# A change to a kernel

A Trainium2 kernel in Tile. Each change is traced through the code before it is run; then its result is given, and at the end why.

## The inputs

From the reference program:

~~~python
D_MODEL = 1024
BATCH = 1
SEQ = 512
DEPTH = 2
HEAD_DIM = 64
MLA_HEADS = 6
MLA_NOPE = 64
MLA_ROPE = 32
MLA_V = 64
MLA_QK = MLA_NOPE + MLA_ROPE
Q_LORA = 256
KV_LORA = 128
SWA_HEADS = 6
SWA_KV_HEADS = 2
SWA_GROUP = SWA_HEADS // SWA_KV_HEADS
WINDOW = 128
SB_HEADS = 4
BLOCK = 128
NUM_BUCKETS = 32
MAX_DISTANCE = 128
D_FF = 2816
ROPE_THETA = 10000.0
EPS = 1e-6
MLA_WIDTH = MLA_HEADS * MLA_V
SWA_WIDTH = SWA_HEADS * HEAD_DIM
SB_WIDTH = SB_HEADS * HEAD_DIM
D_MIX = MLA_WIDTH + SWA_WIDTH + SB_WIDTH
IN_SIZES = (Q_LORA, KV_LORA, MLA_ROPE,
            SWA_HEADS * HEAD_DIM, SWA_KV_HEADS * HEAD_DIM, SWA_KV_HEADS * HEAD_DIM,
            3 * SB_HEADS * HEAD_DIM)
D_IN = Q_LORA + KV_LORA + MLA_ROPE + (SWA_HEADS + 2 * SWA_KV_HEADS) * HEAD_DIM + 3 * SB_HEADS * HEAD_DIM
GRID_W = 64
CTX_LEN = 256
D_MIX_2 = D_MODEL
ATT_W = D_MIX_2 // 2
N_HEADS = ATT_W // HEAD_DIM
N_KV_HEADS = 2
GQA_GROUP = N_HEADS // N_KV_HEADS
KV_W = N_KV_HEADS * HEAD_DIM
CONV_K = 31
def setup_inputs(seed=0):
    out = dict(first_inputs(seed))
    for name, value in second_inputs(seed + 1).items():
        if name != "x":
            out[name + "_2"] = value
    return out
def setup_inputs(seed=0):
    import zlib
    import numpy as np
    out = dict(_drawn_inputs(seed))
    spreads = {}
    factors = {'q_a_norm': 5.783,
     'mla_q_norm': 6.277,
     'mla_k_norm': 6.503,
     'swa_q_norm': 5.161,
     'swa_k_norm': 5.638,
     'sinks': 8.0,
     'ctx_2': 4.221,
     'b_ada_2': 5.412,
     'norm_g_2': 8.0,
     'attn_sink_2': 8.0,
     'conv_b_2': 8.0,
     'conv_ln_g_2': 8.0,
     'conv_ln_b_2': 8.0,
     'b_four_2': 8.0,
     'final_g_2': 2.735}
    for name, (base, spread) in spreads.items():
        noise = np.random.default_rng([zlib.crc32(name.encode()), seed]).standard_normal(out[name].shape)
        drawn = base * np.exp(spread * noise) if base else spread * noise
        out[name] = __import__('jax').numpy.asarray(drawn.astype(out[name].dtype))
    for name, factor in factors.items():
        out[name] = (out[name] * factor).astype(out[name].dtype)
    return out
~~~

## The kernel

This version passes the check below. Parts that the changes do not touch are left out, as marked.

~~~python
import math
from contextlib import ExitStack
import numpy as np
import concourse.bass as bass
import concourse.tile as tile
from concourse import mybir
from concourse._compat import with_exitstack
F32 = mybir.dt.float32
F32R = mybir.dt.float32r
BF16 = mybir.dt.bfloat16
I32 = mybir.dt.int32
AF = mybir.ActivationFunctionType
ALU = mybir.AluOpType
AX = mybir.AxisListType
PSUM = bass.MemoryType.PSUM
DRAM = bass.MemoryType.DRAM
L = 2
EPS = 1e-6
NEG = -1e30
SB = 10
NF = 22
WARM = (7, 8, 8)
TAGS = 'zbzb'
EARLY = ()
MIX = 'nb sp0 nb s0 s0 s0 sp1 s1 s1 na s1 na na na na na na s2 s2 la la s2 s3 s3 w0 p0 p0 p0 w0 s3 gs t0 t0 p1 w1 p1 w0 w0 t0 p2 p1 t0 w1 w1 t1 t0 t1 p2 t1 t1 p2 t1 w1 w2 w2 t2 t2 w2 w2 gw t2 t2 t2 gl'
BIAS_POOL = (4, 5)
BGF, BGD = 5, 3
LO_POOL = (2, 5)
PACEF = (5, 1)
PACEO = (5, 3)
FILL = (1, 0, 1, 0, 1, 0)
CV = (8, 8)
CTX_ORDER = (2, 3, -1, 1, 0)
CTX_CONV = 10
CTX_AT = 0
CTX_FILL = 1
CTX_FIRST = 8
GT = "bb"
CTX_AHEAD = 2
HALVES = ((0, 11), (11, 22))
LNEXP = "natural_log_exp_and_others"
SILU = "silu_and_others"
EXP = "exp_and_others"
SET_OF = ({AF.Ln: LNEXP, AF.Exp: LNEXP, AF.Silu: SILU, AF.Sin: SILU}, {AF.Ln: LNEXP, AF.Exp: EXP, AF.Tanh: EXP})
COLS, ROWS = {}, {}
def _reg(table, spec):
    o = 0
    for name, n in spec:
        table[name] = (o, n)
        o += n
    return o
NCOL = _reg(COLS, [
    ("b_mod", L * 72), ("norm_g", L * 24), ("qa", L * 2), ("kva", L), ("mq", L), ("mk", L),
    ("sq", L), ("sk", L), ("on", L * 8), ("b_ada", L * 24), ("ng2", L * 8), ("cvb", L * 2),
    ("lng", L * 2), ("lnb", L * 2), ("bf", L * 2), ("fg", 8), ("cvw", L * 62)])
NROW = _reg(ROWS, [
    ("sinks", L * 6), ("asink", L * 8), ("rel", 32 * 6), ("gq", L * 32), ("gk", L * 32),
    ("freq", 16)])
def bucket_starts():
    n = np.arange(1, 129).astype(np.float32)
    large = 16 + (np.log(n / np.float32(16)) / np.float32(math.log(8.0)) * np.float32(16)).astype(np.int32)
    large = np.minimum(large, 31)
    full = np.where(n < 16, n.astype(np.int32), large)
    return [float(n[np.argmax(full >= b)]) for b in range(1, 32)]
@with_exitstack
def body(ctx, tc, t, dbg):
    nc = tc.nc
    pool = lambda name, **kw: ctx.enter_context(tc.tile_pool(name=name, bufs=1, **kw))
# ... lines 69 to 74 left out
    def nm(s):
        uid[0] += 1
        return f"{s}_{uid[0]}"
    def bank(tag="b"):
        return pp.tile([128, 512], F32, tag=tag, bufs=4, name=nm(tag))
    def stg(n=512, dt=F32):
        return sp.tile([128, 512], dt, tag="s", bufs=SB, name=nm("s"))[:, 0:n]
    def four(s, tag="o", dt=F32):
        return op.tile([128, 1024], dt, tag=tag, bufs=3 if tag == "o" else 2, name=nm(s))
    def slot(i, dt=F32R, n=512):
        return ap_.tile([128, 512], dt, tag=f"a{i}", name=nm(f"a{i}"))[:, 0:n]
    def hslot(w, k, dt=F32R):
        return hp.tile([128, 512], dt, tag=f"h{w}{k}", name=nm(f"h{w}{k}"))
    def tiny(n):
        return cst.tile([128, 16], F32, tag="tiny", bufs=16, name=nm("tiny"))[:, 0:n]
    cur = {"block": 0, "set": None, "load": None, "ops": []}
    def order(after, before):
        tc.add_manual_dep(after, before.name, mybir.DependencyInfo(
            mybir.DependencyClass.NoSync, mybir.DependencyReason.DATA), reason="table set")
    def act(out, in_, func, want=None, **kw):
        want = want or SET_OF[cur["block"]].get(func)
        if want is None:
            return act_eng.activation(out, in_, func, **kw)
        if cur["set"] != want:
            ld = act_eng.preload_act_table_set(want)
            ld = getattr(ld, "ins", ld)
            for o in cur["ops"]:
                order(ld, o)
            cur.update(set=want, load=ld, ops=[])
        i = act_eng.activation(out, in_, func, **kw)
        i = getattr(i, "ins", i)
        order(i, cur["load"])
        cur["ops"].append(i)
        return i
    anchor = [None]
    def mark(i):
        anchor[0] = getattr(i, "ins", i)
    def behind(i):
        if anchor[0] is not None:
            order(i if isinstance(i, mybir.Instruction) else i.ins, anchor[0])
    def copy(out, in_, scale=1.0):
        return act_eng.activation(out, in_, AF.Copy, scale=scale)
    def tt(out, a, b, o, eng=None):
        return (eng or dve).tensor_tensor(out=out, in0=a, in1=b, op=o)
    def ts(out, a, s1, o1, s2=None, o2=None, eng=None):
        kw = {} if o2 is None else {"op1": o2}
        (eng or dve).tensor_scalar(out=out, in0=a, scalar1=s1, scalar2=s2, op0=o1, **kw)
    def stt(out, a, s, b, o0, o1, **kw):
        return dve.scalar_tensor_tensor(out=out, in0=a, scalar=s, in1=b, op0=o0, op1=o1, **kw)
    def f(x):
        return x.bitcast(F32)
    def split(hi, lo, src, scale=None, eng=None):
        if scale is None:
            copy(hi, src)
            tt(lo, src, f(hi), ALU.subtract, eng)
        else:
            copy(hi, src, scale)
            stt(lo, src, scale, f(hi), ALU.mult, ALU.subtract)
    def mm3(out, w, x, start, stop, **kw):
        (wh, wl), (xh, xl) = w, x
        pe.matmul(out, wh, xh, start=start, stop=False, **kw)
        pe.matmul(out, wh, xl, start=False, stop=False, **kw)
        lastmm[0] = pe.matmul(out, wl, xh, start=False, stop=stop, **kw)
    lastmm = [None]
    def warm(n):
        if lastmm[0] is None or not n:
            return
        a = getattr(lastmm[0], "ins", lastmm[0])
        ps = bank("z")
        for _ in range(n):
            i = pe.matmul(ps, identr, swm, start=True, stop=True)
            order(getattr(i, "ins", i), a)
    def cut(pair, *idx):
        return tuple(a[idx] for a in pair)
    def wload(src, parts, after=None, eng=dve):
        raw = wp.tile([128, 2048], F32, tag="raw", bufs=2, name=nm("raw"))
        n = parts[-1][1]
        ld = sync.dma_start(raw[:, 0:n], src)
        if after is not None:
            order(getattr(ld, "ins", ld), after)
        out = []
        for c0, c1 in parts:
            hi = wp.tile([128, 1024], F32R, tag="wh", bufs=3, name=nm("wh"))
            lo = wp.tile([128, 1024], F32R, tag="wl", bufs=3, name=nm("wl"))
            copy(hi[:, 0:c1 - c0], raw[:, c0:c1])
            tt(lo[:, 0:c1 - c0], raw[:, c0:c1], f(hi[:, 0:c1 - c0]), ALU.subtract, eng)
            out.append((hi, lo))
        return out
    def wjoin(srcs, n):
        out = [(wp.tile([128, 1024], F32R, tag="wh", bufs=3, name=nm("wh")),
                wp.tile([128, 1024], F32R, tag="wl", bufs=3, name=nm("wl")))
               for _ in range(-(-n * len(srcs) // 1024))]
        for i, src in enumerate(srcs):
            raw = wp.tile([128, 2048], F32, tag="raw", bufs=2, name=nm("raw"))
            sync.dma_start(raw[:, 0:n], src)
            a = i * n
            while a < (i + 1) * n:
                b = min(a // 1024 * 1024 + 1024, (i + 1) * n)
                hi, lo = cut(out[a // 1024], slice(None), slice(a % 1024, a % 1024 + b - a))
                split(hi, lo, raw[:, a - i * n:b - i * n], eng=gp)
                a = b
        return out
    def wload_slots(src, slots, eng):
        raw = wp.tile([128, 2048], F32, tag="raw", bufs=2, name=nm("raw"))
        sync.dma_start(raw, src)
        out = []
        for i in range(4):
            a = (slot(slots[2 * i]), slot(slots[2 * i + 1]))
            split(*a, raw[:, i * 512:(i + 1) * 512], eng=eng)
            out.append(a)
        return out
    cols = cst.tile([128, NCOL], F32, name="cols")
    sync.dma_start(cols, t["cols"])
    rows = cst.tile([128, NROW], F32, name="rows")
    sync.dma_start(rows, t["rows"].broadcast_to([128, NROW]))
    def col(name, i, n=1, p=128):
        o = COLS[name][0] + i
        return cols[0:p, o:o + n]
    def row(name, i, n):
        o = ROWS[name][0] + i
        return rows[:, o:o + n]
    nsinks = L * 14
    nrows = cst.tile([128, nsinks], F32, name="nrows")
    def nrow(name, i, n):
        o = ROWS[name][0] + i
        return nrows[:, o:o + n]
    def filled(name, n, v):
        a = cst.tile([128, n], F32, name=name)
        gp.memset(a, v)
        return a
    def rounded(name, a, n):
        r = cst.tile([128, n], F32R, name=name)
        gp.tensor_copy(r, a)
        return r
# ... lines 209 to 212 left out
    ident = cst.tile([128, 128], F32, name="ident")
# ... lines 214 to 227 left out
    swm = cst.tile([128, 512], F32R, name="swm")
    bef = cst.tile([128, 128], F32R, name="bef")
# ... lines 230 to 239 left out
    X = []
    for k in range(8):
        a = xp.tile([128, 512], F32, name=f"x{k}")
# ... lines 243 to 247 left out
    def load_c(name, tag):
        a = cst.tile([128, 1024], F32, tag="cbc", name=nm("c")) if tag == "cbc" else four("c")
        sync.dma_start(a, t[name].broadcast_to([128, 1024]))
        i = act(a, a, AF.Silu)
        behind(i)
        cs[name] = a
    modtiles = {}
    def modtile(l, j):
        if (l, j) not in modtiles:
            modtiles[l, j] = cst.tile([128, 8], F32, name=f"mod{l}_{j}")
        return modtiles[l, j]
    def mod_dots(src, pairs, tag="m"):
        raw = four("mraw", tag)
        sync.dma_start(raw, src)
        for n, (vec, dst) in enumerate(pairs):
            if n + 1 < len(pairs):
                o = sp.tile([128, 1024], BF16, tag="s", bufs=SB, name=nm("scr"))
            else:
                o = raw
            behind(stt(o, raw, 1.0, vec, ALU.mult, ALU.mult, accum_out=dst))
    load_c("c", "cbc")
    MOD = {}
    def mod1_gen(l, js):
        for j in js:
            r = modtile(l, j)
            for k in range(8):
                mod_dots(t["wmod"][l * 72 + j * 8 + k], [(cs["c"], r[:, k:k + 1])])
                if k == 7:
                    b = col("b_mod", l * 72 + j * 8, 8)
                    tt(r, r, b, ALU.add)
                    if j in (1, 4, 7):
                        stt(r, r, 1.0, col("norm_g", l * 24 + (j // 3) * 8, 8), ALU.add, ALU.mult)
                    elif j in (2, 8):
                        ts(r, r, 0.5, ALU.mult)
                    MOD[l, j] = r
                yield
    def mods_first(ks):
        if (0, 0) not in MOD:
            MOD[0, 0], MOD[0, 1] = modtile(0, 0), modtile(0, 1)
        sh, A = MOD[0, 0], MOD[0, 1]
        for k in ks:
            c = slice(k, k + 1)
            for j, r in enumerate((sh, A)):
                mod_dots(t["wmod"][j * 8 + k], [(cs["c"], r[:, c])], "om"[(2 * k + j) % 5 % 2])
                tt(r[:, c], r[:, c], col("b_mod", j * 8 + k), ALU.add)
            stt(A[:, c], A[:, c], 1.0, col("norm_g", k), ALU.add, ALU.mult)
    MOD2 = {}
    def mod2_gen(l):
        load_c("c2", "Vh")
        load_c("cc", "Vl")
        for j in range(3):
            vecs = ["c2"] if (l == 1 and j == 2) else ["c2", "cc"]
            rs = {v: cst.tile([128, 8], F32, name=f"ada{l}_{j}_{v}") for v in vecs}
            for k in range(8):
                mod_dots(t["wada"][l * 24 + j * 8 + k], [(cs[v], rs[v][:, k:k + 1]) for v in vecs])
                if k == 7:
                    for v in vecs:
                        tt(rs[v], rs[v], col("b_ada", l * 24 + j * 8, 8), ALU.add)
                        if j == 1:
                            stt(rs[v], rs[v], 1.0, col("ng2", l * 8, 8), ALU.add, ALU.mult)
                        MOD2[l, j, v] = rs[v]
                yield
    background = []
    def bg(n=1):
        for _ in range(n):
            while background:
                try:
                    next(background[0])
                    break
                except StopIteration:
                    background.pop(0)
    def run(gen):
        for _ in gen:
            pass
    def rsqrt(v, n):
        g = cst.tile([128, 16], I32, tag="tiny", bufs=16, name=nm("guess"))[:, 0:n]
        ts(g, v.bitcast(I32), 1, ALU.logical_shift_right)
        ts(g, g, -1.0, ALU.mult, 1597463007.0, ALU.add)
        y, z = g.bitcast(F32), tiny(n)
        for _ in range(3):
            stt(z, y, -0.5, y, ALU.mult, ALU.mult)
            tt(z, z, v, ALU.mult)
            stt(y, z, 1.5, y, ALU.add, ALU.mult)
        return y
    def rsqrt_ln(v, n):
        y, z = tiny(n), tiny(n)
        act(y, v, AF.Ln)
        act(y, y, AF.Exp, LNEXP, scale=-0.5)
        stt(z, y, -0.5, y, ALU.mult, ALU.mult)
        tt(z, z, v, ALU.mult)
        stt(y, z, 1.5, y, ALU.add, ALU.mult)
        return y
    def rsqrt_act(src, n, over):
        y, z, v = tiny(n), tiny(n), tiny(n)
        act(y, src, AF.Ln, scale=1.0 / over, bias=epsc)
        act(y, y, AF.Exp, LNEXP, scale=-0.5)
        ts(v, src, 1.0 / over, ALU.mult, EPS, ALU.add)
        stt(z, y, -0.5, y, ALU.mult, ALU.mult)
        tt(z, z, v, ALU.mult)
        stt(y, z, 1.5, y, ALU.add, ALU.mult)
        return y
    def colsum(tiles, n, fill=0):
        ps = bank("z")
        for m, a in enumerate(tiles):
            if m == len(tiles) - 1:
                warm(fill)
            for i in range(n // 128):
                lastmm[0] = pe.matmul(ps[:, i:i + 1], a[:, i * 128:(i + 1) * 128], one, start=m + i == 0,
                                      stop=True, skip_group_check=True)
        return ps[:, 0:n // 128]
    def squares(tiles, n, eng=gp):
        acc = None
        for i, a in enumerate(tiles):
            s = stg(n)
            act_eng.activation(s, a, AF.Square)
            if acc is None:
                acc = s
            elif i < len(tiles) - 1:
                tt(acc, acc, s, ALU.add, eng)
            else:
                return [acc, s]
        return [acc]
    def spread(cols_, n):
        pb = bank("z")[:, 0:n]
        for i in range(n // 128):
            lastmm[0] = pe.matmul(pb[:, i * 128:(i + 1) * 128], cols_[:, i:i + 1].to_broadcast([128, 128]),
                                  ident, start=True, stop=True)
        return pb
    def inv_rms(sq, n, over, ln=True, fill=(0, 0, 0)):
        if ln:
            r = rsqrt_act(colsum(sq, n, fill[0]), n // 128, over)
            warm(fill[1])
            r = spread(r, n)
            warm(fill[2])
            return r
        v = tiny(n // 128)
        ts(v, colsum(sq, n), 1.0 / over, ALU.mult, EPS, ALU.add)
        return spread(rsqrt(v, n // 128), n)
    def rms_cols(sq, n=512, over=1024, fill=0):
        return rsqrt_act(colsum(sq, n, fill), n // 128, over)
    def norm_mod(xs, n, A, sh, dst, sq=None, cols_=None):
        y = spread(cols_, n) if cols_ is not None else inv_rms(sq or squares(xs, n), n, 1024, fill=WARM)
        los = []
# ... lines 391 to 401 left out
    TH = (slice(0, 256), slice(256, 512))
    class Ending:
        def __init__(self, use):
            self.use = use
            self.done = None
        def early(self):
            self.acc = squares(X[0:6], 512)
        def half(self, c):
            sq = [a[:, c] for a in self.acc]
            for k in (6, 7):
                sq.append(stg(256))
                act_eng.activation(sq[-1], X[k][:, c], AF.Square)
            r = colsum(sq, 256)
            self.done = [lastmm[0]]
            y = spread(rsqrt_act(r, 2, 1024), 256)
            self.done.append(lastmm[0])
            self.use(y, c)
        def pace(self, d, i, at):
            if self.done and i == at[d]:
                a, b = (getattr(z, "ins", z) for z in (lastmm[0], self.done[d]))
                order(a, b)
    def modulated(A, sh):
        h = []
        def use(y, c):
            if not h:
                h.extend(h_tiles())
            los = []
            for k in range(8):
                u = stg(256)
                i = stt(u, X[k][:, c], A[:, k:k + 1], y, ALU.mult, ALU.mult)
                if k > 1:
                    order(getattr(i, "ins", i), los[k - 2])
                hi, lo = cut(h[k], slice(None), c)
                act_eng.activation(hi, u, AF.Identity, bias=sh[:, k:k + 1])
                if k in LO_POOL:
                    v = stg(256)
                    act_eng.activation(v, u, AF.Identity, bias=sh[:, k:k + 1])
                    tt(lo, v, f(hi), ALU.subtract, gp)
                else:
                    i = stt(lo, u, sh[:, k:k + 1], f(hi), ALU.add, ALU.subtract)
                los.append(getattr(i, "ins", i))
            mark(los[-1])
        return Ending(use), h
    def h_tiles():
        return [(hslot("h", k), hslot("l", k)) for k in range(8)]
    def gu_load(src, eng=dve):
        return [cut(a, slice(None), slice(i * 512, i * 512 + 512))
                for a in wload(src, [(0, 1024), (1024, 2048)], eng=eng) for i in range(2)]
    def ffn(l, gu, dn, js, ji, per_f, per_d, h=None, sq=None, first=(), side=None, ending=None):
        byhalf = h is not None
        if not byhalf:
            h = h_tiles()
            norm_mod(X, 512, MOD[l, js + 1], MOD[l, js], h, sq)
        def upd(d, ps, c=slice(None)):
            i = stt(X[d][:, c], ps, MOD[l, ji][:, d:d + 1], X[d][:, c], ALU.mult, ALU.add)
            mark(i)
        for half, (f0, f1) in enumerate(HALVES):
            acts = []
            for fi in range(f0, f1):
                w = first[fi] if fi < len(first) else gu_load(t[gu][l * NF + fi], gp if fi == 0 else dve)
                tag = "z" if fi == 2 and first else "b"
                pg, pu = bank(tag), bank(tag)
                for c in TH if byhalf and fi == 0 else (slice(0, 512),):
                    for k in range(8):
                        o = (k % 2) * 256
                        hk = cut(h[k], slice(None), c)
                        mm3(pg[:, c], cut(w[k // 2], slice(None), slice(o, o + 128)), hk, k == 0, k == 7)
                        mm3(pu[:, c], cut(w[k // 2], slice(None), slice(o + 128, o + 256)), hk, k == 0, k == 7)
                s = stg()
                act(s, pg, AF.Silu)
                mark(tt(s, s, pu, ALU.mult))
                i = fi - f0
                a = (slot(2 * i), slot(2 * i + 1))
                split(*a, s)
                acts.append(a)
                bg(per_f)
            n = f1 - f0
            for d in range(6 if half and ending else 8):
                w = wload(t[dn][l * 16 + half * 8 + d], [(0, 768), (768, n * 128)])
                ps = bank("z")
                for i in range(n):
                    j, c = (0, i * 128) if i < 6 else (1, (i - 6) * 128)
                    mm3(ps, cut(w[j], slice(None), slice(c, c + 128)), acts[i], i == 0, i == n - 1)
                if half and d >= CTX_AT and side:
                    side = None if next(side) else side
                upd(d, ps)
                bg(per_d)
        if ending:
            w = wjoin([t[dn][l * 16 + 14 + d] for d in range(2)], n * 128)
            ending.early()
            for c in TH:
                for d in range(2):
                    ps = bank()[:, 0:256]
                    for i in range(n):
                        o = (d * n + i) * 128
                        mm3(ps, cut(w[o // 1024], slice(None), slice(o % 1024, o % 1024 + 128)),
                            cut(acts[i], slice(None), c), i == 0, i == n - 1)
                        ending.pace(d, i, PACEF)
                    upd(6 + d, ps, c)
                ending.half(c)
    CT = cst.tile([128, 4, 16], F32, name="CT")
    ST = cst.tile([128, 4, 16], F32, name="ST")
    bias_d = dp.tile([3, 128, 1024], F32, name="bias_d")
    def positions():
# ... lines 506 to 509 left out
        pci = cst.tile([128, 4], I32, name="pci")
        sync.dma_start(pci, t["posc"])
        pc = cst.tile([128, 4], F32, name="pc")
# ... lines 513 to 543 left out
        return n
    def bias_gen():
        n = positions()
        accs = [four("bacc") for _ in range(3)]
        dl = stg(192).rearrange("p (b h) -> p b h", h=6)
        rel = row("rel", 0, 192).rearrange("p (b h) -> p b h", h=6)
        gp.tensor_copy(dl[:, 0], rel[:, 0])
        tt(dl[:, 1:32], rel[:, 1:32], rel[:, 0:31], ALU.subtract)
        nv = n.rearrange("p (n k) -> p n k", n=4)
        yield
        for b, thr in enumerate(bucket_starts()):
            g = stg()
            gv = g.rearrange("p (n k) -> p n k", n=4)
            ts(g, n, thr, ALU.is_ge)
            for p in range(3):
                av = accs[p].rearrange("p (i n k) -> p i n k", n=4, i=2)
                for i in range(2):
                    d = dl[:, b + 1, p * 2 + i:p * 2 + i + 1]
                    d0 = dl[:, 0, p * 2 + i:p * 2 + i + 1]
                    if p * 2 + i in BIAS_POOL:
                        if b == 0:
                            act_eng.activation(av[:, i], gv, AF.Identity, scale=d, bias=d0)
                        else:
                            m = stg()
                            copy(m, g, d)
                            tt(av[:, i], av[:, i], m.rearrange("p (n k) -> p n k", n=4), ALU.add, gp)
                    elif b == 0:
                        ts(av[:, i], gv, d, ALU.mult, dl[:, 0, p * 2 + i:p * 2 + i + 1], ALU.add)
                    else:
                        stt(av[:, i], gv, d, av[:, i], ALU.mult, ALU.add)
                yield
        for p in range(3):
            sync.dma_start(bias_d[p], accs[p])
        yield
    def proj_t(src, h, n, ntiles=2, tag="b", byhalf=False):
        wd = ntiles * 128
        w = wload(src, [(0, 4 * wd), (4 * wd, 8 * wd)])
        ps = [bank(tag)[:, 0:n] for _ in range(ntiles)]
        for th in TH if byhalf else (slice(0, n),):
            for k in range(8):
                for j in range(ntiles):
                    c = (k % 4) * wd + j * 128
                    mm3(ps[j][:, th], cut(w[k // 4], slice(None), slice(c, c + 128)),
                        cut(h[k], slice(None), th), k == 0, k == 7)
        return ps
    def proj_gen(src, h, n, done):
        w = wload(src, [(0, 1024), (1024, 2048)])
        ps = [bank()[:, 0:n] for _ in range(2)]
        for k in range(8):
            for j in range(2):
                c = (k % 4) * 256 + j * 128
                mm3(ps[j], cut(w[k // 4], slice(None), slice(c, c + 128)), h[k], k == 0, k == 7)
            if k % 2 and k < 7:
                yield
        done(ps)
        yield
    def proj_n(srcs, h, width, ntt):
        ps = [bank()[:, 0:width] for _ in range(ntt)]
        per = 8 // len(srcs)
        for s, src in enumerate(srcs):
            hf = per // 2
# ... lines 605 to 612 left out
    def headsum(dst, ps, nh, hd, scale=1.0):
        s = stg(nh * hd)
        act_eng.activation(s, ps, AF.Square, scale=scale)
        dve.tensor_reduce(out=dst, in_=s.rearrange("p (h d) -> p h d", h=nh), axis=AX.X, op=ALU.add)
    def bc(a, shape):
        while len(a.shape) < len(shape):
            a = a.unsqueeze(len(a.shape))
        return a.to_broadcast(shape)
    def vtile(p):
        v = tuple(vp.tile([128, 768], F32R, tag=f"V{g}{p}", name=nm(f"V{g}{p}")) for g in "hl")
        for a in v:
            gp.memset(f(a).rearrange("p (t x) -> p t x", x=192)[:, :, 64:128], 0.0)
        return tuple(a.rearrange("p (t x) -> p t x", x=192) for a in v)
    def v_evac(v, i, src, scale=None):
        sv = src.rearrange("p (j d) -> p j d", j=2)
        hi, lo = (a[:, i].rearrange("p (j d) -> p j d", d=64)[:, 0:3:2] for a in v)
        if scale is None:
            copy(hi, sv)
            tt(lo, sv, f(hi), ALU.subtract)
        else:
            copy(hi, sv, scale)
            stt(lo, sv, scale, f(hi), ALU.mult, ALU.subtract)
    def vhalf(v, i, r):
        return cut(v, slice(None), i, slice(r * 64, r * 64 + 128))
    def scale_rows(x, c):
        ts(x, x, c, ALU.mult, 0.0, ALU.add, eng=gp)
    def strict(a, o):
        gp.affine_select(out=a[:, o:o + 128], in_=a[:, o:o + 128], pattern=[[1, 128]],
                         compare_op=ALU.is_gt, fill=0.0, base=0, channel_multiplier=-1)
    def four_r(s):
        return four(s + "h", "o", F32R), four(s + "l", "m", F32R)
# ... lines 644 to 652 left out
        def store():
            big = four_r("sb")
            c = stg(512, F32R)
            return big, (c[:, 0:256], c[:, 256:512])
        def part(st, j, n):
            o = place[j][2]
            return cut(st[1], slice(None), slice(0, n)) if o is None else cut(st[0], slice(None), slice(o, o + n))
# ... lines 660 to 759 left out
    def latent_proj(l, g, w3, cq, ckv, skv, ekv, kper, v, qk):
        (wq, oq), (wkv, okv) = (((w3[o // 1024]), o % 1024) for o in (g * 640, g * 640 + 384))
        for hf in range(2):
            qkt = wp.tile([128, 1024], F32, tag="wh" if hf == 0 else "wl", bufs=3, name=nm("qk"))
# ... lines 764 to 808 left out
    def latent_turn(l, qk, slots):
        T = []
# ... lines 811 to 821 left out
    def latent_scores(q, k):
        big = wp.tile([128, 2048], F32, tag="raw", bufs=2, name=nm("E"))
        E = []
        for n in range(4):
            N = (n + 1) * 128
# ... lines 827 to 838 left out
    def latent_probs(E):
        big = four_r("pt")
        c = stg(512, F32R)
        P = []
# ... lines 843 to 851 left out
    def latent_out(P2, v, O):
        po = bank("z")
        for i in range(2):
            for j in range(4):
                mm3(po[:, j * 128:512], vhalf(v, j, i), P2[i][j], i + j == 0, i + j == 4)
        copy(O, po)
    CG, SG = {}, {}
    def rope(x, cg, sg, nh):
        n = 2 * nh * 32
        s = stg(2 * n)
        av, bv = (s[:, i * n:(i + 1) * n].rearrange("p (t h d) -> p t h d", t=2, h=nh) for i in range(2))
        wide = lambda z, n: z.unsqueeze(2).to_broadcast([128, 2, nh, n])
        tt(av, x, wide(cg, 32), ALU.mult, gp)
        tt(bv[:, :, :, 0:16], x[:, :, :, 16:32], wide(sg[:, :, 0:16], 16), ALU.mult, gp)
        tt(bv[:, :, :, 16:32], x[:, :, :, 0:16], wide(sg[:, :, 16:32], 16), ALU.mult, gp)
        tt(x, av, bv, ALU.add, gp)
    def rope_tables(l):
        for n in "qk":
            c = cst.tile([128, 4, 32], F32, tag=f"CG{n}", name=nm("CG"))
            s = cst.tile([128, 4, 32], F32, tag=f"SG{n}", name=nm("SG"))
            g = row("g" + n, l * 32, 32)
            for h in range(2):
                gh = g[:, h * 16:(h + 1) * 16].unsqueeze(1).to_broadcast([128, 4, 16])
                tt(c[:, :, h * 16:(h + 1) * 16], CT, gh, ALU.mult, gp)
                tt(s[:, :, (1 - h) * 16:(2 - h) * 16], ST, gh, ALU.mult, gp)
            ts(s[:, :, 0:16], s[:, :, 0:16], -1.0, ALU.mult, eng=gp)
            CG[n], SG[n] = c, s
    def group_norm(O, l, base, over, mix):
        y = inv_rms(squares([o for o in O], 512), 512, over)
        for i, o in enumerate(O):
            s = stg()
            stt(s, o, col("on", l * 8 + base + i), y, ALU.mult, ALU.mult)
            mix[base + i] = ((hslot("h", base + i), hslot("l", base + i)) if base == 6 else
                             tuple(slot((16 if base == 0 else 8) + 2 * i + j) for j in range(2)))
            split(*mix[base + i], s, eng=gp if i % 2 else dve)
    def out_proj(src, l, y, n, ks, after, upd, cs=range(4), ending=None, mid=None):
        k0, k1 = min(ks), max(ks) + 1
        km = k1 if k1 - k0 <= 4 else (k0 + k1) // 2
        parts = [(0, (km - k0) * 256)] + ([((km - k0) * 256, (k1 - k0) * 256)] if km < k1 else [])
        for c in cs:
            w = wload(t[src][l * 4 + c][:, k0 * 256:k1 * 256], parts, after)
            byhalf = ending and c == 3
            if byhalf:
                if mid:
                    mid()
                ending.early()
            for th in TH if byhalf else (slice(0, n),):
                for j in range(2):
                    ps = bank()[:, 0:th.stop - th.start]
                    for i, k in enumerate(ks):
                        m, o = (0, k - k0) if k < km else (1, k - km)
                        o = o * 256 + j * 128
                        mm3(ps, cut(w[m], slice(None), slice(o, o + 128)), cut(y[k], slice(None), th),
                            i == 0, i == len(ks) - 1)
                        if byhalf:
                            ending.pace(j, i, PACEO)
                    upd(2 * c + j, ps, th)
                if byhalf:
                    ending.half(th)
    def mixer(l, h, ending):
        rope_tables(l)
        V = [vtile(p) for p in range(3)]
# ... lines 914 to 937 left out
        def sp(p):
            ps = proj_t(t["wt"][l * 3 + p], h, 512, tag=TAGS[p], byhalf=p == 0)
            a = (slot(4 * p), slot(4 * p + 1))
            split(*a, ps[0], scale=0.125)
            b = (slot(4 * p + 2), slot(4 * p + 3))
            split(*b, ps[1])
            g_["sqk", p] = a, b
            yield
        def s(p, r):
            def po():
                if r == 0:
                    g_["spo", p] = bank("z")
                return g_["spo", p]
            yield from stick(r, *g_["sqk", p], V[p], po)
            if r == 1:
                O[6 + p] = stg()
                copy(O[6 + p], po())
            yield
        def na():
            ps = proj_n([t["wna"][l * 2 + i] for i in range(2)], h, 416, 4)
            kper = cst.tile([128, 4, 32], F32, tag="kper", name=nm("kper"))
            g_["kper"] = kper
            g_["kpe2"] = kpe2 = cst.tile([128, 4], F32, tag="kpe2", name=nm("kpe2"))
# ... lines 961 to 993 left out
        def la():
# ... lines 995 to 1006 left out
            g_["va"] = va = cst.tile([128, 4], F32, tag="va", name=nm("va"))
# ... lines 1008 to 1010 left out
            g_["skv"] = skv = cst.tile([128, 4], F32, tag="skv", name=nm("skv"))
# ... lines 1012 to 1014 left out
        def lp(g):
            if g == 0:
                ek = cst.tile([128, 16], F32, tag="ekv", name=nm("ekv"))
# ... lines 1018 to 1031 left out
        def w(p):
            S = []
            yield from window(l, p, g_["qs"][p], g_["ks"], S)
            def out():
                O[3 + p] = hslot("l", 3 + p, F32)
                return O[3 + p]
            yield from window_out(p, S, V[2], out)
        def t_(g):
            T = g_["T", g]
# ... lines 1041 to 1051 left out
        def norm(base, n, over):
            group_norm(O[base:base + n], l, base, over, mix)
            yield
        def upd(d, ps, c):
            stt(X[d][:, c], ps, MOD[l, 5][:, d:d + 1], X[d][:, c], ALU.mult, ALU.add)
        def x():
            for c in range(4):
                out_proj("wout", l, mix, 512, EARLY, None, upd, (c,))
                yield
        live = {}
        make = {"nb": nb, "na": na, "la": la, "x": x}
        make.update({f"sp{p}": (lambda p=p: sp(p)) for p in range(2)})
        make.update({f"s{i}": (lambda i=i: s(i // 2, i % 2)) for i in range(4)})
        make.update({f"p{g}": (lambda g=g: lp(g)) for g in range(3)})
        make.update({f"w{g}": (lambda g=g: w(g)) for g in range(3)})
        make.update({f"t{g}": (lambda g=g: t_(g)) for g in range(3)})
        make.update({"gs": lambda: norm(6, 2, 256), "gw": lambda: norm(3, 3, 384), "gl": lambda: norm(0, 3, 384)})
        for name in MIX.split():
            if name not in live:
                live[name] = make[name]()
            next(live[name])
        for name, gen in live.items():
            assert next(gen, None) is None, name
        out_proj("wout", l, mix, 512, [k for k in (6, 7, 4, 5, 3, 0, 1, 2) if k not in EARLY], g_["last"], upd,
                 ending=ending)
    def halves(slots, k, dt=F32R):
        key = (slots[k // 2], dt)
        if k % 2 == 0:
            hv[key] = slot(slots[k // 2], dt)
        return hv[key][:, (k % 2) * 256:(k % 2) * 256 + 256]
    hv = {}
    pre = []
    def silu2(out, ps):
        act(out, ps, AF.Tanh, scale=0.5)
        stt(out, out, 1.0, ps, ALU.add, ALU.mult)
    def glu(pa, pb, u, n):
        v = u[:, 15:15 + n]
        act(v, pb, AF.Tanh, scale=0.5)
        stt(v, v, 1.0, pa, ALU.add, ALU.mult)
        gp.memset(u[:, 0:15], 0.0)
        gp.memset(u[:, 15 + n:30 + n], 0.0)
    def conv_gen(l, us, accs, n):
        cw = cst.tile([128, 62], F32, tag="cw", name=nm("cw"))
        ts(cw, col("cvw", l * 62, 62), 0.5, ALU.mult)
        yield
        for k in range(31):
            for j in range(2):
                x, w, a = us[j][:, k:k + n], cw[:, j * 31 + k:j * 31 + k + 1], accs[j]
                if k == 0:
                    ts(a, x, w, ALU.mult, col("cvb", l * 2 + j), ALU.add)
                else:
                    stt(a, x, w, a, ALU.mult, ALU.add)
            yield
    def conv_norm(accs, n):
        m = tiny(n // 128)
        ts(m, colsum(accs, n), 1.0 / 256, ALU.mult)
        ps = spread(m, n)
        for j in range(2):
            tt(accs[j], accs[j], ps, ALU.subtract)
        y = inv_rms(squares(accs, n), n, 256, False)
        for j in range(2):
            tt(accs[j], accs[j], y, ALU.mult)
    def conv_out(l, accs, gates, n, ys):
        for j in range(2):
            th = stg(n)
            ts(accs[j], accs[j], col("lng", l * 2 + j), ALU.mult, col("lnb", l * 2 + j), ALU.add)
            act(th, accs[j], AF.Tanh, scale=0.5)
            tt(gates[j], gates[j], accs[j], ALU.mult, gp)
            stt(accs[j], th, 1.0, gates[j], ALU.add, ALU.mult)
            split(*ys[j], accs[j], scale=0.25)
# ... lines 1122 to 1183 left out
    def attn_ctx(l, q, kc, vc, gates, ys, more):
        E = {}
        def scores(u):
            p, i = divmod(u, 2)
            rr = slice(i * 64, i * 64 + 64)
            ps = bank("z")
            for n in range(2):
                mm3(ps[:, n * 256:n * 256 + 256], cut(q[p], rr, slice(n * 128, n * 128 + 128)),
                    cut(kc, rr, slice(None)), n == 0, True, skip_group_check=n == 1)
            E[u] = e = stg()
            soft(l, i, p, [(ps[:, n * 256:n * 256 + 256], e[:, n * 256:n * 256 + 256]) for n in range(2)])
# ... lines 1195 to 1220 left out
    def attn_x(l, q, k, v, kc, vc, gates, ys, place, more):
        E = {}
        step = [0]
        def scores(u, ns):
# ... lines 1225 to 1228 left out
            for n in ns:
                lo, hi = max(n - 1, 0), min(n + 1, 3)
                N = (hi - lo + 1) * 128
# ... lines 1232 to 1238 left out
                if cb is None:
                    mm3(b[:, 256:512], qn, cut(kc, rr, slice(None)), False, True, skip_group_check=True)
                    N = 512
# ... lines 1242 to 1270 left out
        def after():
            more(step[0])
            step[0] += 1
# ... lines 1274 to 1293 left out
    def ctx_norm(l, src, tiles):
        C = []
        for i in range(2):
            a = four("ctx")
            sync.dma_start(a, src[i])
            C.extend(a[:, k * 256:(k + 1) * 256] for k in range(4))
        hc = [tuple(hslot(*z)[:, 0:512] for z in (tiles[i], tiles[4 + i])) for i in range(4)]
        hc = [cut(hc[k // 2], slice(None), slice(k % 2 * 256, k % 2 * 256 + 256)) for k in range(8)]
        norm_mod(C, 256, MOD2[l, 1, "cc"], MOD2[l, 0, "cc"], hc)
        return hc
# ... lines 1304 to 1319 left out
    def ctx_gen(l, kvs):
        hc = ctx_norm(l, t["ctx"], [("h", k) for k in range(8)])
        yield
        kt = tuple(vp.tile([128, 768], F32R, tag=f"V{g}2", name=nm("kc")) for g in "hl")
# ... lines 1324 to 1355 left out
        def gate(c, ps):
            for j in range(2):
                a = halves((8, 9, 10, 11), 2 * c + j, F32)
                silu2(a, ps[j])
                gates[2 * c + j] = a
        def four_in(ps):
            for j in range(2):
                fu.append((halves((12,), j), halves((13,), j)))
                split(*fu[-1], ps[j])
        def rest():
            for c in CTX_ORDER:
                done = four_in if c < 0 else lambda ps: gate(c, ps)
                yield from proj_gen(t["wt2"][l * 7 + (2 if c < 0 else 3 + c)], hc, 256, done)
            pre.append(x_norm(0, pre.pop()))
            yield
# ... lines 1371 to 1373 left out
        def more():
            for _ in range(CTX_FILL):
                next(fill, None)
            for _ in range(2):
                next(conv, None)
        ys = [(halves((18, 19, 20, 21), k), halves((0, 1, 2, 3), k)) for k in range(8)]
        after = attn_ctx(l, q, kc, vc, gates, ys[0:4], more)
# ... lines 1381 to 1392 left out
        def upd(d, ps, c):
            c = stg(256)
            sl = (d // 4, slice(None), slice(d % 4 * 256, d % 4 * 256 + 256))
            sync.dma_start(c, t["ctx"][sl])
            stt(c, ps, MOD2[l, 2, "cc"][:, d:d + 1], c, ALU.mult, ALU.add)
            sync.dma_start(ctx_d[sl], c)
        out_proj("wout2", l, ys, 256, (0, 1, 2, 3, 6, 7, 4, 5), after, upd)
        yield
    ctx_d = dp.tile([2, 128, 1024], F32, name="ctx_d")
    def x_norm(l, cols_=None):
        h = h_tiles()
        norm_mod(X, 512, MOD2[l, 1, "c2"], MOD2[l, 0, "c2"], h, cols_=cols_)
        return h
    def layer2(l, rot, kc, vc, side, late, h, ending, mid=None):
        v = vtile(0)
        byhalf = len(h) > 0
# ... lines 1409 to 1433 left out
        def gate(c, ps):
            for j in range(2):
                a = slot(2 * c + j, F32)
                silu2(a, ps[j])
                gates[2 * c + j] = a
# ... lines 1439 to 1453 left out
        def four_in(ps):
            for j in range(2):
                fu.append((slot(18 + 2 * j), slot(19 + 2 * j)))
                split(*fu[-1], ps[j])
        ys = [None] * 8
        def rest():
            for c in (0, 1, None):
                if c == 1:
                    run(conv)
                    conv_norm(accs, 512)
                done = four_in if c is None else lambda ps: gate(c, ps)
                yield from proj_gen(t["wt2"][l * 7 + (2 if c is None else 3 + c)], h, 512, done)
                if c is None:
                    ys[4:6] = [(slot(j), hslot("l", 6 + j)) for j in range(2)]
                    conv_out(l, accs, gates[0:2], 512, ys[4:6])
            ys[6:8] = [(slot(2 + j), slot(18 + j)) for j in range(2)]
            yield from fourier_gen(l, fu, 512, gates[2:4], ys[6:8], "dft512",
                                   lambda i: (hslot("h", i % 4), hslot("l", i % 4)))
        fill = rest()
        def more(i):
            for _ in range(FILL[i % 6]):
                next(fill, None)
            next(conv, None)
        after = attn_x(l, q, k, v, kc, vc, gates, ys,
                       lambda p: (slot(4 + p), slot(8 + 2 * p)), more)
        run(fill)
        def upd(d, ps, c):
            stt(X[d][:, c], ps, MOD2[l, 2, "c2"][:, d:d + 1], X[d][:, c], ALU.mult, ALU.add)
        late()
        out_proj("wout2", l, ys, 512, (4, 5, 6, 7, 0, 1, 2, 3), after, upd, ending=ending, mid=mid)
    def rotate(src, tab, nh):
        a, b = stg(nh * 64), stg(nh * 64)
        dve.tensor_tensor(out=a.rearrange("p (h d) -> p h d", h=nh), in0=src.rearrange("p (h d) -> p h d", h=nh),
                          in1=tab[:, 0:64].unsqueeze(1).to_broadcast([128, nh, 64]), op=ALU.mult)
        v5 = lambda z, w: z.rearrange("p (h a w d) -> p h a w d", a=2, w=2, d=16)[:, :, :, w]
        sn = tab[:, 64:128].rearrange("p (a w d) -> p a w d", a=2, w=2)
        for w in range(2):
            dve.tensor_tensor(out=v5(b, w), in0=v5(src, 1 - w),
                              in1=sn[:, :, w].unsqueeze(1).to_broadcast([128, nh, 2, 16]), op=ALU.mult)
        tt(a, a, b, ALU.add, gp)
        return a
    kvs = []
    side = ctx_gen(0, kvs)
    sq0 = squares(X, 512, dve)
    mods_first((0, 1))
    w0 = [gu_load(t["gu1"][0], gp)]
    mods_first((2, 3))
    for i in (1, 2):
        w0.append(wload_slots(t["gu1"][i], list(range(22 - 8 * i, 30 - 8 * i)), gp))
        mods_first((2 * i + 2, 2 * i + 3))
    h = None
    for l in range(L):
        if l == 0:
            background.extend([mod1_gen(0, (2, 3, 4)), bias_gen(), mod1_gen(0, (5, 6, 7))])
        else:
            background.append(mod2_gen(0))
        ending, hn = modulated(modtile(l, 4), modtile(l, 3))
        if l == 0:
            ffn(l, "gu1", "dn1", 0, 2, BGF, BGD, sq=sq0, first=w0, ending=ending)
        else:
            ffn(l, "gu1", "dn1", 0, 2, 2, 3, h, ending=ending)
        bg(1000)
        h = hn
        ending, hn = modulated(modtile(l, 7), modtile(l, 6))
        mixer(l, h, ending)
        h = hn
        background.extend([mod1_gen(0, (8,)), mod1_gen(1, range(9))] if l == 0 else [mod2_gen(1)])
        ending, hn = modulated(modtile(1, 1), modtile(1, 0)) if l == 0 else (None, None)
        ffn(l, "gu2", "dn2", 6, 8, 3, 2, h, side=side if l else None, ending=ending)
        h = hn
        bg(1000)
    rot = cst.tile([128, 1024], F32, tag="cbc", name="rot")
    sync.dma_start(rot[:, 0:512], t["rot"])
    rot = rot[:, 0:512].rearrange("p (t x) -> p t x", t=4)
    cur["block"] = 1
    while len(kvs) < 4:
        next(side)
    next(side)
    kt, vt, kv, _ = kvs
    got = {}
    def late():
        got["hc"] = ctx_norm(1, ctx_d, [("h", 4), ("h", 5), ("h", 6), ("h", 7), ("l", 4), ("l", 5), ("h", 2), ("l", 2)])
    def mid():
        got["kv"] = ctx_kv(1, got["hc"], kt, vt)
    ending, hn = modulated(MOD2[1, 1, "c2"], MOD2[1, 0, "c2"])
    layer2(0, rot, *kv, side, late, (), ending, mid)
    osrc = t["out"].rearrange("(k p) t -> k p t", p=128)
    def finish(y, c):
        for k in range(8):
            stt(X[k][:, c], X[k][:, c], col("fg", k), y, ALU.mult, ALU.mult)
            sync.dma_start(osrc[k][:, c], X[k][:, c])
    layer2(1, rot, *got["kv"], iter(()), lambda: None, hn, Ending(finish))
def _chunks(w, cols, per):
    K = w.shape[0] // 128
    out = []
    for c in range(0, len(cols), per):
        a = np.stack([w[:, cols[c + j]].reshape(K, 128, -1) for j in range(per)], axis=2)
        out.append(a.transpose(1, 0, 2, 3).reshape(128, -1))
    return np.stack(out)
def layout(inp):
# ... lines 1554 to 1561 left out
    a["wada"] = g["w_ada_2"].transpose(0, 2, 1).reshape(L * 24, 128, 1024)
    for n, s in (("gu1", "w_ffn1_gu"), ("gu2", "w_ffn2_gu")):
        a[n] = g[s].reshape(L, 8, 128, 2, NF, 128).transpose(0, 4, 2, 1, 3, 5).reshape(L * NF, 128, 2048)
    for n, s in (("dn1", "w_ffn1_down"), ("dn2", "w_ffn2_down")):
        a[n] = g[s].reshape(L, 2, 11, 128, 8, 128).transpose(0, 1, 4, 3, 2, 5).reshape(L * 16, 128, 1408)
    w = g["w_in"]
    T = lambda o: slice(o, o + 128)
# ... lines 1569 to 1571 left out
    a["wckv"] = np.concatenate([_chunks(w[l], [T(256)], 1) for l in range(L)])
    hd = lambda o, hs: np.concatenate([np.arange(o + 64 * h, o + 64 * h + 64) for h in hs])
    nb = np.concatenate([np.arange(800, 928), np.arange(sb + 512, sb + 768), np.arange(928, 1056)])
    na = np.concatenate([np.arange(384, 416), hd(416, (0, 3, 1, 4, 2, 5))])
    for n, ix in (("wnb", nb), ("wna", na)):
        a[n] = w[:, :, ix].reshape(L, 2, 4, 128, len(ix)).transpose(0, 1, 3, 2, 4).reshape(L * 2, 128, -1)
    uq = g["w_uq"].reshape(L, 2, 128, 3, 192)
    ukv = g["w_ukv"].reshape(L, 128, 6, 2, 64)
# ... lines 1580 to 1587 left out
    D = [T(128 * d) for d in range(8)]
# ... lines 1589 to 1634 left out
_DBG = None
def kernel(**inputs):
    import concourse.bacc as bacc
    from concourse.bass_utils import run_bass_kernel_spmd
    nc = bacc.Bacc("TRN2", target_bir_lowering=False, num_devices=1)
    arrays = layout(inputs)
    t = {n: nc.dram_tensor(n, a.shape, mybir.dt.from_np(a.dtype), kind="ExternalInput").ap()
         for n, a in arrays.items()}
    t["out"] = nc.dram_tensor("out", (1024, 512), F32, kind="ExternalOutput").ap()
    with tile.TileContext(nc, schedule_with_timeline_sim=True) as tc:
        body(tc, t, _DBG and (lambda name, ap: _DBG(nc, name, ap)))
    r = run_bass_kernel_spmd(nc, [arrays], core_ids=[0])
    return np.ascontiguousarray(r.results[0]["out"].T)[None]
~~~

## The check

Each version is built for the chip and then run in the instruction-level simulator with its race detector on. The run must end, and the outputs must be finite and agree with the reference within bounds. A version can fail by a data race, a semaphore race, a deadlock, NaN or inf, wrong values, a read of memory that it has not written, or a refusal by the build. The simulator fills memory that was never written with NaN and refuses most reads of bytes that still belong to an earlier tile. Tile gives a tile its slot at its first write; tiles of one tag take their slots in the order in which the code first writes them, while other ready work may be reordered; a deadlock over slots is found when the kernel is built. The race detector takes semaphore waits and drains, with what follows from them, as order. Queue order serves between TensorE's matmuls and transposes, except in the row-tile case below; on another engine it does not order a compute instruction's write after an earlier compute instruction's read, whatever the distance. It also counts as data races, when nothing orders them, two engines on one PSUM bank and 32-partition quadrant, reads included; two matmuls from different row tiles of one tiling mode into one bank and quadrant; and two Pool instructions in which different Q7 cores both read or both write the same 16 partitions, the cores being counted from each operand's start partition. A wait on an engine's compute instruction covers its earlier compute instructions. Most reads of SBUF or PSUM bytes last written under another tensor's name are refused, padding included.

## Change 1, to the kernel above

~~~diff
--- before.py
+++ after.py
@@ -24,7 +24,9 @@
 EARLY = ()
 MIX = 'nb sp0 nb s0 s0 s0 sp1 s1 s1 na s1 na na na na na na s2 s2 la la s2 s3 s3 w0 p0 p0 p0 w0 s3 gs t0 t0 p1 w1 p1 w0 w0 t0 p2 p1 t0 w1 w1 t1 t0 t1 p2 t1 t1 p2 t1 w1 w2 w2 t2 t2 w2 w2 gw t2 t2 t2 gl'
 BIAS_POOL = (4, 5)
-BGF, BGD = 5, 3
+DOT, BUCKET = 1.3, 3.3
+SPARE_F, SPARE_D = 4.8, 3.6
+MIX_DOTS = 2
 LO_POOL = (2, 5)
 PACEF = (5, 1)
 PACEO = (5, 3)
@@ -108,7 +110,7 @@
         return i
     anchor = [None]
     def mark(i):
-        anchor[0] = getattr(i, "ins", i)
+        anchor[0] = i if isinstance(i, mybir.Instruction) else i.ins
     def behind(i):
         if anchor[0] is not None:
             order(i if isinstance(i, mybir.Instruction) else i.ins, anchor[0])
@@ -280,7 +282,7 @@
                     elif j in (2, 8):
                         ts(r, r, 0.5, ALU.mult)
                     MOD[l, j] = r
-                yield
+                yield DOT
     def mods_first(ks):
         if (0, 0) not in MOD:
             MOD[0, 0], MOD[0, 1] = modtile(0, 0), modtile(0, 1)
@@ -308,14 +310,24 @@
                         MOD2[l, j, v] = rs[v]
                 yield
     background = []
+    def bg_step():
+        while background:
+            try:
+                return next(background[0]) or 0.0
+            except StopIteration:
+                background.pop(0)
+        return None
     def bg(n=1):
         for _ in range(n):
-            while background:
-                try:
-                    next(background[0])
-                    break
-                except StopIteration:
-                    background.pop(0)
+            bg_step()
+    owed = [0.0]
+    def bg_for(spare):
+        owed[0] += spare
+        while owed[0] > 0:
+            c = bg_step()
+            if c is None:
+                return
+            owed[0] -= c
     def run(gen):
         for _ in gen:
             pass
@@ -474,7 +486,8 @@
                 a = (slot(2 * i), slot(2 * i + 1))
                 split(*a, s)
                 acts.append(a)
-                bg(per_f)
+                if fi >= len(first):
+                    per_f()
             n = f1 - f0
             for d in range(6 if half and ending else 8):
                 w = wload(t[dn][l * 16 + half * 8 + d], [(0, 768), (768, n * 128)])
@@ -485,7 +498,7 @@
                 if half and d >= CTX_AT and side:
                     side = None if next(side) else side
                 upd(d, ps)
-                bg(per_d)
+                per_d()
         if ending:
             w = wjoin([t[dn][l * 16 + 14 + d] for d in range(2)], n * 128)
             ending.early()
@@ -550,7 +563,7 @@
         gp.tensor_copy(dl[:, 0], rel[:, 0])
         tt(dl[:, 1:32], rel[:, 1:32], rel[:, 0:31], ALU.subtract)
         nv = n.rearrange("p (n k) -> p n k", n=4)
-        yield
+        yield 2 * BUCKET
         for b, thr in enumerate(bucket_starts()):
             g = stg()
             gv = g.rearrange("p (n k) -> p n k", n=4)
@@ -571,7 +584,7 @@
                         ts(av[:, i], gv, d, ALU.mult, dl[:, 0, p * 2 + i:p * 2 + i + 1], ALU.add)
                     else:
                         stt(av[:, i], gv, d, av[:, i], ALU.mult, ALU.add)
-                yield
+                yield BUCKET
         for p in range(3):
             sync.dma_start(bias_d[p], accs[p])
         yield
@@ -1070,6 +1083,7 @@
             if name not in live:
                 live[name] = make[name]()
             next(live[name])
+            bg(MIX_DOTS)
         for name, gen in live.items():
             assert next(gen, None) is None, name
         out_proj("wout", l, mix, 512, [k for k in (6, 7, 4, 5, 3, 0, 1, 2) if k not in EARLY], g_["last"], upd,
@@ -1504,22 +1518,25 @@
     h = None
     for l in range(L):
         if l == 0:
-            background.extend([mod1_gen(0, (2, 3, 4)), bias_gen(), mod1_gen(0, (5, 6, 7))])
+            background.extend([mod1_gen(0, (2,)), bias_gen(), mod1_gen(0, (3, 4))])
         else:
             background.append(mod2_gen(0))
         ending, hn = modulated(modtile(l, 4), modtile(l, 3))
         if l == 0:
-            ffn(l, "gu1", "dn1", 0, 2, BGF, BGD, sq=sq0, first=w0, ending=ending)
+            ffn(l, "gu1", "dn1", 0, 2, lambda: bg_for(SPARE_F), lambda: bg_for(SPARE_D), sq=sq0, first=w0,
+                ending=ending)
         else:
-            ffn(l, "gu1", "dn1", 0, 2, 2, 3, h, ending=ending)
+            ffn(l, "gu1", "dn1", 0, 2, lambda: bg(2), lambda: bg(3), h, ending=ending)
         bg(1000)
+        if l == 0:
+            background.append(mod1_gen(0, (5, 6, 7)))
         h = hn
         ending, hn = modulated(modtile(l, 7), modtile(l, 6))
         mixer(l, h, ending)
         h = hn
         background.extend([mod1_gen(0, (8,)), mod1_gen(1, range(9))] if l == 0 else [mod2_gen(1)])
         ending, hn = modulated(modtile(1, 1), modtile(1, 0)) if l == 0 else (None, None)
-        ffn(l, "gu2", "dn2", 6, 8, 3, 2, h, side=side if l else None, ending=ending)
+        ffn(l, "gu2", "dn2", 6, 8, lambda: bg(3), lambda: bg(2), h, side=side if l else None, ending=ending)
         h = hn
         bg(1000)
     rot = cst.tile([128, 1024], F32, tag="cbc", name="rot")
~~~

### Trace

1. The diff, hunk by hunk.
   - Constants: `BGF, BGD` are replaced by `DOT, BUCKET = 1.3, 3.3`, `SPARE_F, SPARE_D = 4.8, 3.6` and `MIX_DOTS = 2`.
   - `mark`: takes an `Instruction` as is, otherwise `.ins`.
   - `mod1_gen`: yields `DOT`. It uses tag "m" (2 slots) and tiles `mod{l}_{j}`.
   - `bg_step`, `bg`, `bg_for`: new pacing by cost, with `owed`.
   - `ffn`: `per_f()` is called only for `fi >= len(first)`, and `per_d()` after each down chunk.
   - `bias_gen`: yields `2 * BUCKET` once, then `BUCKET`. It uses tag "o" (3 slots) and tag "s".
   - `mixer`: calls `bg(MIX_DOTS)` after each MIX entry.
   - Main loop: the background list becomes js (2,), bias, (3, 4). js (5, 6, 7) are queued for the mixer. The calls pass lambdas.

2. `mark` and the callers. `mark(i)` in `upd` gets what `stt` returns, and `mark(tt(s, s, pu, ALU.mult))` gets what `tt` returns. `mark(los[-1])` gets an object already passed through `getattr(i, "ins", i)`. Could the last one lack `.ins`? `behind` and `act` already tell the two kinds apart with the same `isinstance`, and an unwrapped instruction takes the first branch. This closes.

3. `bg_step` return values. `next(background[0]) or 0.0` turns the bare `yield` of `bias_gen` and `mod2_gen` into 0.0. `None` comes back only when the list is empty. In `bg(1000)` the extra calls do nothing. In `bg_for`, a zero-cost step leaves `owed` unchanged and the loop goes on to the next step, so it ends. A generator that finishes is popped and the next one starts in the same call. This closes.

4. The gate value of layer 0's first FFN. `upd` reads `MOD[l, ji]` = `MOD[0, 2]` first at half 0, d = 0. Is it there by then?
   - `len(first)` is 3 (`w0` holds one entry plus two), so fi = 0, 1, 2 give no call, and fi = 3..10 give 8 calls of 4.8.
   - Call 1: owed 4.8, 3.5, 2.2, 0.9, -0.4, which is 4 dots.
   - Call 2: owed 4.4, 3.1, 1.8, 0.5, -0.8, again 4 dots, 8 in all. At k == 7 of j = 2 `MOD[l, j] = r` is set.
   - So `MOD[0, 2]` exists after fi = 4, before d = 0. This closes.

5. The remaining background of that FFN, with its costs.
   - `bias_gen`: the first yield costs 6.6. Where is the inner yield? It stands at the indentation of the body of `for p in range(3)`, after the `for i` loop, so there is one per (bucket, p). `bucket_starts()` returns `range(1, 32)`, 31 values, which gives 93 yields of 3.3 = 306.9. The final yield costs 0.
   - The bias therefore costs 313.5. With the 8 dots of js (2,) at 10.4, 323.9 must be paid before the first step of `mod1_gen(0, (3, 4))`.

6. The spare time handed out.
   - f calls: HALVES cover 22 values of fi, less 3, which gives 19 × 4.8 = 91.2.
   - d calls: `range(6 if half and ending else 8)` gives 8 + 6 = 14, and 14 × 3.6 = 50.4.
   - The total is 141.6. `bg_for` stops when `owed` is at or below 0, so it overshoots by less than one step, at most 3.3. Less than 145 is paid in all.
   - Trips of the bias: call 3 starts at owed 4.0. The 6.6 step brings it to -2.6, then call 4 gives 2.2 and one bucket step of 3.3 brings it to -1.1. A middle call gives about 1.5 steps. At the last d call about (141.6 - 17.0) / 3.3 ≈ 38 of the 93 inner steps have run.
   - The old pacing gave 22 × 5 + 14 × 3 = 152 steps for 24 + 95 + 24 = 143, so everything finished inside `ffn`. The new pacing does not.

7. Who needs js 3 and 4, and when? Before the call: `ending, hn = modulated(modtile(l, 4), modtile(l, 3))`. Inside `ffn`, after the d loop, `if ending:` runs `wjoin`, `ending.early()`, then for each half `ending.half(c)`. That calls `self.use(y, c)`, whose body is `stt(u, X[k][:, c], A[:, k:k + 1], y, ...)`, `activation(hi, u, AF.Identity, bias=sh[:, k:k + 1])` and `stt(lo, u, sh[:, k:k + 1], ...)`. A is `mod0_4` and sh is `mod0_3`.

8. Who writes `mod0_3` and `mod0_4`? `modtile` only calls `cst.tile`, which writes nothing. `mods_first` writes `modtile(0, 0)` and `modtile(0, 1)` only. The `accum_out=dst` and `tt(r, r, b, ALU.add)` writes come from `mod1_gen(0, (3, 4))`, whose first step lies behind the bias in the list. Could some other call in `ffn` drain the list before the ending? The ending branch has no `per_f`, `per_d` or `bg`. The next drain is `bg(1000)`, after `ffn` returns. By then the uses in both halves and all eight k have been traced. So the code reads A and sh before any instruction has written them.

9. Could scheduling rescue this? Dependencies follow the order in which the code is traced. A later write after an earlier read is a write-after-read, so the writer is held behind the reader. The tile gets its slot only at the first write, and the reads precede it. No schedule makes the data valid. This follows to a failure: a read of bytes never written under that name.

10. The unfinished bias across the ending, briefly. `accs` keep all three "o" slots, and `n`, `dl` and perhaps one `g` keep "s" slots. The ending takes `stg` tiles one after another: two accumulated squares, two 256-wide squares and short-lived u and v, against SB = 10. "o" is not asked for in the ending. `bg(1000)` empties the bias before the mixer. No cycle shows here.

11. The mixer dots, briefly. js (5, 6, 7) make 24 steps. At two per MIX entry they end after 12 entries, well before `out_proj` reads `MOD[l, 5]` and before the ending reads `modtile(0, 7)` and `modtile(0, 6)`. `mraw` shares tag "m" with the low tiles of `four_r`. The dot needs only its DMA, `cs["c"]` and an earlier anchor, so an `mraw` slot is freed without any later "m" tile. Parts of `stick` are left out, but waiting for an earlier "m" tile adds no dependence of that tile on the dot. At l = 1 the list is empty in the mixer.

12. Weighing. The fault of steps 5 to 9 is certain on every schedule, since it is fixed by the trace order and by a margin of 323.9 against under 145. If the simulator let the read go, the bytes would be NaN, but the unwritten read comes first. The mixer interleaving shows no fault. The forecast is a read of unwritten `mod0_4` (and `mod0_3`) in the ending of layer 0's first FFN.

Verdict before the run: it reads memory that it has not written, or goes out of bounds (chance of passing: 3 in 100).

### Result

The version read memory that it had not written, or went out of bounds.

~~~text
RuntimeError: Attempt to read data for sbuf tensor mod0_4_301 (id: 86) accessed memory that's uninitialized
~~~

## Trying a fix

Steps 5 to 9 of the trace already found this fault. The message's `mod0_4` is the tile from `modtile(l, 4)`, read as `A` in the ending; 323.9 is owed before the first step of `mod1_gen(0, (3, 4))`, which writes it. A repair must trace both tiles' dots before the ending; queueing them ahead of `bias_gen()` does that and keeps the pacing.

~~~diff
--- before.py
+++ after.py
@@ -1519,5 +1519,5 @@
     for l in range(L):
         if l == 0:
-            background.extend([mod1_gen(0, (2,)), bias_gen(), mod1_gen(0, (3, 4))])
+            background.extend([mod1_gen(0, (2, 3, 4)), bias_gen()])
         else:
             background.append(mod2_gen(0))
~~~

The 24 dots cost 31.2, and the eight calls of half 0 hand out 38.4, so `mod0_2`, `mod0_3` and `mod0_4` are all written before the ending. The bias then runs about 32 of its 93 inner steps in the FFN; `bg(1000)` traces the rest before the mixer. The risk is the bias holding three "o" slots and one "s" slot across the ending, or the untried dots between MIX entries; neither shows a cycle. Chance of passing: 86 in 100.

The patched version passed the check.

The run confirms that queueing the dots of js 3 and 4 ahead of the bias cures the fault, and that the bias left unfinished across the ending builds and passes; the patched version was not run on a chip. Pacing by cost and the mixer dots stay. Only the bias's place ahead of those 16 dots is given up. That the bias had run about 32 inner steps by then is a count from the code, which the run does not report. By that count the try names two "s" slots too few: after 32 steps the bias stands between `p` = 1 and `p` = 2 of its eleventh bucket, so `g` is still to be read and holds an "s" slot beside `dl`, and so does `n`, which the later buckets read. The try's finding of no cycle also rested partly on left-out lines, those of `stick` and `positions` among them.

## Why change 1 failed

What decides the case is the check's rule that a version can fail by a read of memory that it has not written; here the scalar read of `mod0_4` is refused. `modtile` only allocates, so a modulation tile is readable only once its dots have been traced, and `bg(1000)` after `ffn` comes too late for the ending.

The unchanged kernel queued `mod1_gen(0, (2, 3, 4))` first. Its 24 steps ran within five `bg(5)` calls.

By the code's order a chip would be harmed too: the reads take whatever the bytes hold, and the modulated activations are wrong (not run).

The trace in hindsight. The forecast was right. Steps 5 to 8 decided it: the cost queued ahead of `mod1_gen(0, (3, 4))` against what the calls pay, then the absence of any drain before the ending. Step 2 is wrong in one detail, which does not touch the forecast: `act` has no `isinstance` test but unwraps with `getattr(i, "ins", i)`; only `behind` uses `isinstance`. The patched version keeps the mixer dots, which supports step 11; that step rested partly on left-out lines of `stick`. It also carries the unfinished bias across the ending, which supports step 10.

To carry over. When background work that produces operands is reordered or paced by cost, sum the cost queued ahead of each producer against the budget paid before its first traced reader, and look for a full drain between them.
